# A change to a kernel

A Trainium2 kernel in raw Bass. Each change is traced through the code before it is run; then its result is given, and at the end why.

## The inputs

From the reference program:

~~~python
D_MODEL = 1024
BATCH = 1
SEQ = 512
DEPTH = 2
N_A_LAYERS = DEPTH // 2
N_B_LAYERS = DEPTH - N_A_LAYERS
PLE_DIM = 256
D_FF = 4 * D_MODEL
NORM_EPS = 1e-6
RWKV_HEAD = 64
RWKV_HEADS = D_MODEL // RWKV_HEAD
DECAY_LORA = max(32, int(round(D_MODEL ** 0.5 * 1.8 / 32)) * 32)
AAA_LORA = max(32, int(round(D_MODEL ** 0.5 * 1.8 / 32)) * 32)
GATE_LORA = max(32, int(round(0.6 * D_MODEL ** 0.8 / 32)) * 32)
GN_EPS = 64e-5
DIFF_HEAD = 64
DIFF_HEADS = D_MODEL // (2 * DIFF_HEAD)
DIFF_QK = DIFF_HEADS * 2 * DIFF_HEAD
DIFF_V = DIFF_HEADS * 2 * DIFF_HEAD
Q_BLOCK = 128
N_BUCKETS = 32
MAX_DIST = 128
kernel_name = "yoco_rwkv7_diffattn_hybrid"
_drawn_inputs = setup_inputs
def setup_inputs(seed: int = 0) -> dict:
    key = jax.random.key(seed)
    ks = iter(jax.random.split(key, 40))
    nrm = lambda shape, s: jax.random.normal(next(ks), shape, jnp.float32) * s
    uni = lambda shape, lo, hi: jax.random.uniform(next(ks), shape, jnp.float32, lo, hi)
    D, NA, NB = D_MODEL, N_A_LAYERS, N_B_LAYERS
    return {
        "x": nrm((BATCH, SEQ, D), 1.0),
        "p": nrm((DEPTH, BATCH, SEQ, PLE_DIM), 1.0),
        "norm_g": 1.0 + nrm((DEPTH, 3, D), 0.05),
        "mlp_w1": nrm((DEPTH, D, D_FF), D ** -0.5),
        "mlp_w2": nrm((DEPTH, D_FF, D), D_FF ** -0.5),
        "ple_w_up": nrm((DEPTH, PLE_DIM, D), PLE_DIM ** -0.5),
        "ple_w_gate": nrm((DEPTH, D, D), D ** -0.5),
        "rwkv_mix": uni((NA, 6, D), 0.0, 1.0),
        "rwkv_w_rkvo": nrm((NA, 4, D, D), D ** -0.5),
        "rwkv_w0": uni((NA, D), -4.0, 1.0),
        "rwkv_w1": nrm((NA, D, DECAY_LORA), D ** -0.5),
        "rwkv_w2": nrm((NA, DECAY_LORA, D), 0.5 * DECAY_LORA ** -0.5),
        "rwkv_a0": nrm((NA, D), 0.1),
        "rwkv_a1": nrm((NA, D, AAA_LORA), D ** -0.5),
        "rwkv_a2": nrm((NA, AAA_LORA, D), AAA_LORA ** -0.5),
        "rwkv_g1": nrm((NA, D, GATE_LORA), D ** -0.5),
        "rwkv_g2": nrm((NA, GATE_LORA, D), GATE_LORA ** -0.5),
        "rwkv_k_k": 0.85 + nrm((NA, D), 0.05),
        "rwkv_k_a": 1.0 + nrm((NA, D), 0.05),
        "rwkv_r_k": nrm((NA, RWKV_HEADS, RWKV_HEAD), 0.1),
        "rwkv_ln_w": 1.0 + nrm((NA, D), 0.05),
        "rwkv_ln_b": nrm((NA, D), 0.02),
        "kv_norm_g": 1.0 + nrm((D,), 0.05),
        "w_k_shared": nrm((D, DIFF_QK), D ** -0.5),
        "w_v_shared": nrm((D, DIFF_V), D ** -0.5),
        "k_norm_g": 1.0 + nrm((DIFF_HEAD,), 0.05),
        "diff_w_q": nrm((NB, D, DIFF_QK), D ** -0.5),
        "diff_q_norm_g": 1.0 + nrm((NB, DIFF_HEAD), 0.05),
        "diff_lam": nrm((NB, 4, DIFF_HEAD), 0.1),
        "diff_subln_g": 1.0 + nrm((NB, 2 * DIFF_HEAD), 0.05),
        "diff_w_o": nrm((NB, DIFF_V, D), DIFF_V ** -0.5),
        "rel_bias": nrm((N_BUCKETS, DIFF_HEADS), 0.5),
    }
def setup_inputs(seed=0):
    import zlib
    import numpy as np
    out = dict(_drawn_inputs(seed))
    spreads = {}
    factors = {'rwkv_w1': 2.931,
     'rwkv_w2': 2.918,
     'rwkv_a0': 2.71,
     'rwkv_k_k': 4.864,
     'rwkv_ln_b': 4.792,
     'kv_norm_g': 2.918,
     'k_norm_g': 5.953,
     'diff_q_norm_g': 5.622,
     'diff_lam': 7.351,
     'diff_subln_g': 3.316}
    for name, (base, spread) in spreads.items():
        noise = np.random.default_rng([zlib.crc32(name.encode()), seed]).standard_normal(out[name].shape)
        drawn = base * np.exp(spread * noise) if base else spread * noise
        out[name] = __import__('jax').numpy.asarray(drawn.astype(out[name].dtype))
    for name, factor in factors.items():
        out[name] = (out[name] * factor).astype(out[name].dtype)
    return out
~~~

## The kernel

This version passes the check below. Parts that the changes do not touch are left out, as marked.

~~~python
import math
from contextlib import ExitStack
import numpy as np
import concourse.bass as bass
from concourse import mybir
F32 = mybir.dt.float32
F32R = mybir.dt.float32r
ALU = mybir.AluOpType
ACT = mybir.ActivationFunctionType
AX = mybir.AxisListType
P = 128
D = 1024
S = 512
CT = D // P
TT = S // P
FF = 4 * D
PLE = 256
HD = 64
CH = 64
QUAD = 4
NQ = CT * S // (CH * QUAD)
BL = 32
HALF = NQ // 2
BUCKETS, MAX_DIST = 32, 128
LAMBDA_INIT = 0.8 - 0.6 * math.exp(-0.3)
KAPPA = math.exp(-0.5)
# ... lines 27 to 29 left out
 V_W0, V_A0, V_KK, V_KA, V_LNW, V_LNB, V_RK) = range(20)
NV = 20
MIX_R, MIX_W, MIX_K, MIX_V, MIX_A, MIX_G = range(6)
# ... lines 33 to 41 left out
C_END = C_SEG + S
# ... lines 43 to 79 left out
class Link:
# ... lines 81 to 86 left out
        self.eng.wait_ge(self.sem, self.n)
# ... lines 88 to 100 stand in the diff
          rwkv_w2, rwkv_a0, rwkv_a1, rwkv_a2, rwkv_g1, rwkv_g2, rwkv_k_k, rwkv_k_a, rwkv_r_k, rwkv_ln_w,
          rwkv_ln_b, kv_norm_g, w_k_shared, w_v_shared, k_norm_g, diff_w_q, diff_q_norm_g, diff_lam,
          diff_subln_g, diff_w_o, rel_bias, consts, out):
    bias_rows = nc.dram_tensor("bias_rows", [8, 640], F32, kind="Internal").ap()
    ctx = ExitStack()
    with ctx:
# ... lines 107 to 109 left out
        def at(name, offset, shape, dtype=F32):
            size = int(np.prod(shape[1:])) * 4
            assert offset + size <= slab_bytes, (name, offset, size)
            return nc.alloc_sbuf_tensor_at(name, shape, dtype, offset=base + offset)
        W_RAW, W_HI, W_LO, XH, XL, XX = 0, 16384, 32768, 49152, 65536, 81920
        ST, HIDH, HIDL, RSTD, TMP, CST = 98816, 180736, 186880, 193024, 195072, 203264
        wraw = at("wraw", W_RAW, [P, 2, 2048])
        whi = at("whi", W_HI, [P, 2, 2048], F32R)
        wlo = at("wlo", W_LO, [P, 2, 2048], F32R)
        xh = at("xh", XH, [P, CT, S], F32R)
        xl = at("xl", XL, [P, CT, S], F32R)
# ... lines 121 to 130 stand in the diff
        cst = at("cst", CST, [P, C_END])
        PV = at("PV", CST + 4 * C_END, [P, CT, NV])
        small = at("small", CST + 4 * C_END + 4 * CT * NV, [P, 224])
        x_ss, x_rms = small[:, 4:8], small[:, 112:116]
        hv = small[:, 0:4]
        omka = small[:, 12:20]
# ... lines 137 to 140 left out
        lamw = small[:, 108:112]
        subg = small[:, 160:161]
        qk_gain = small[:, 161:162]
        one_col = small[:, 184:217]
        St = at("St", ST, [P, 5, CT, S])
        LW, R_, K_, A_, V_ = range(5)
# ... lines 147 to 153 left out
        prep_a = at("prep_a", HIDH, [P, S])
        prep_b = at("prep_b", HIDL, [P, S])
# ... lines 156 to 181 left out
        KT = at("KT", ST, [P, CT, S])
# ... lines 183 to 196 left out
        pb = [ctx.enter_context(nc.psum_tensor(f"pb{i}", [P, S], F32)) for i in range(8)]
# ... lines 198 to 203 left out
        dg_a = cst[:, None, C_DGA:C_DGA + BL].to_broadcast([P, NB, BL])
# ... lines 205 to 211 stand in the diff
            x_unit kv_mm kv_ev bt_mm bt_ev lo_ev vz0 vz1 vb0 vb1 ks_mm ll_ev x5_mm xb_ev t5_mm tt_ev
# ... lines 213 to 224 left out
        def vec(c, v):
            return PV[:, c, v:v + 1]
        def block_rows(w, m2):
            return w.rearrange("(k p) n -> p k n", p=P)[:, :, bass.ds(m2 * 256, 256)]
# ... lines 229 to 251 left out
            return tmp[:, 2 + i % 2, :] if i < 14 else q_last[i - 14][:, :]
# ... lines 253 to 259 stand in the diff
                sp.dma_start(xtok[:, t, :], x[0, t * P:(t + 1) * P, :]).then_inc(s.x_in[t], 16)
            raw = (s.raw0, s.raw1)
            def slot_free(n):
                sp.wait_ge(s.w_lo, n - 1)
            def load(n, par, parts):
                for dst, src in parts:
                    sp.dma_start(dst, src).then_inc(raw[par], 16)
            r0 = wraw[:, 0, :]
            r1 = wraw[:, 1, :]
            def cols(r, w, k=CT):
                return r[:, 0:k * w].rearrange("p (k n) -> p k n", n=w)
            w1v = rwkv_w1[0].rearrange("(k p) n -> p k n", p=P)
# ... lines 272 to 281 stand in the diff
                        sp.wait_ge(s.w_lo, n0 + 2 * i + h - 1)
                        v = block_rows(w, 2 * i + h)
                        for q in range(2):
                            sp.dma_start(cols(wraw[:, (n0 + h) % 2, :], 256)[:, 4 * q:4 * q + 4, :],
                                         v[:, 4 * q:4 * q + 4, :]).then_inc(raw[(n0 + h) % 2], 16)
            def mlp(layer, n0):
                for half in range(2):
# ... lines 289 to 297 left out
                    with sp.Fori(0, 4) as i:
                        for h in range(2):
                            sp.wait_ge(s.w_lo, m0 + 2 * i + h - 1)
                            rows = mlp_w2[layer][half * 2048 + h * 1024:half * 2048 + (h + 1) * 1024, :]
                            v = block_rows(rows, i)
                            for q in range(2):
                                sp.dma_start(cols(wraw[:, (m0 + h) % 2, :], 256)[:, 4 * q:4 * q + 4, :],
                                             v[:, 4 * q:4 * q + 4, :]).then_inc(raw[(m0 + h) % 2], 16)
                    if half == 0:
                        sp.wait_ge(s.hid_rdy, 32 * layer + 16)
                        sp.dma_start(ptok[:, :, :], p[layer, 0].rearrange("(t p) d -> p t d", p=P)).then_inc(s.p_in, 16)
            def up(layer, n):
                slot_free(n)
# ... lines 311 to 317 stand in the diff
            sp.dma_start(gn_c[:, :], consts[:, C_CEN:C_HOT]).then_inc(s.gnc_in, 16)
            for k in range(2):
                sp.wait_ge(s.y_mm[k], HALF)
            for t in range(TT):
                sp.dma_start(xtok2[:, t, :], x[0, t * P:(t + 1) * P, :]).then_inc(s.x2_in, 16)
# ... lines 323 to 350 left out
        def _(pool):
# ... lines 352 to 360 left out
            def low(n, par, rng, first):
                pool.wait_ge(s.w_hi, n + 1)
                if not first:
                    pool.wait_ge(s.pe_step, 8 * (n - 1))
                if rng.stop == 2048:
                    front = slice(0, 1024)
                    pool.tensor_tensor(wlo[:, par, front], wraw[:, par, front], whi[:, par, front].bitcast(F32),
                                       ALU.subtract)
# ... lines 369 to 389 stand in the diff
# ... lines 390 to 438 left out
        def _(pe):
            mm = pe.matmul
            def three(o, n, w, xs, first, last):
                (wh, wl), (ah, al) = w, xs
                mm(o, wh, ah, start=first, stop=False)
                mm(o, wh, al, start=False, stop=False)
                return mm(o, wl, ah, start=False, stop=last)
            def wslice(par, c0):
                return whi[:, par, c0:c0 + P], wlo[:, par, c0:c0 + P]
            def xs(k):
                return xh[:, k, :], xl[:, k, :]
            pe.wait_ge(s.cst_in, 16)
            def input_turn(c, t):
                return mm(pb[c][:, t * P:(t + 1) * P], xtok[:, t, c * P:(c + 1) * P], rstd[:, t * P:(t + 1) * P],
# ... lines 453 to 468 stand in the diff
            ins.then_inc(s.x_tr, 1)
# ... lines 470 to 478 left out
            def shared_total_two():
                for m in range(2):
# ... lines 481 to 487 stand in the diff
                        pe.wait_ge(s.x_ready, x_base + k + 1)
# ... lines 489 to 523 stand in the diff
                    j = c % 4
                    mm(pb[4 + c // 4][32 * j:32 * j + 32, :], bones[:, 0:P:4], tmp[:, c % 2, :], start=True, stop=True)\
                        .then_inc(s.kk_ps, 1)
                return f
            def kk_spread(c):
                def f():
                    pe.wait_ge(s.kk_rs, 1 + c // 4)
                    if c >= 3:
                        pe.wait_ge(s.kn, KB_BEFORE[c])
                    r = slice(32 * (c % 4), 32 * (c % 4) + 32)
                    mm(pb[KB_BANK[c]][:, :], ex2[r, :], rstd[r, :], start=True, stop=True).then_inc(s.kb_ps, 1)
                return f
            def b_score(q):
                def f():
                    c0, t = units_of(q)
# ... lines 539 to 559 left out
            def two_scores(q):
                def f():
                    b_score(q)()
                    b_score(q + 1)()
                return f
            def kk_two(c):
                def f():
# ... lines 567 to 588 stand in the diff
# ... lines 589 to 603 left out
            def k_score(q, u):
                c0, t = units_of(q)
# ... lines 606 to 1095 left out
        def _(act):
            A = act.activation
            raw = (s.raw0, s.raw1)
# ... lines 1099 to 1101 left out
            for dst, src in ((vrows[0:6, :], norm_g.rearrange("a b n -> (a b) n")), (vrows[6:7, :], row(kv_norm_g)),
                             (vrows[7:13, :], rwkv_mix[0]), (vrows[13:14, :], rwkv_w0), (vrows[14:15, :], rwkv_a0),
# ... lines 1104 to 1111 stand in the diff
                if free is not None:
                    act.wait_ge(s.pe_step, free + k + 1)
                if gain is None:
                    A(xh[:, k, :], src, ACT.Copy).then_inc(s.x_hi, 1)
                else:
                    A(xh[:, k, :], src, ACT.Copy, scale=gain).then_inc(s.x_hi, 1)
# ... lines 1118 to 1122 left out
            for t in range(TT):
                act.wait_ge(s.x_in[t], 16)
                if t >= 2:
                    act.wait_ge(s.x_sq, t - 1)
                A(tmp[:, 2 * (t % 2):2 * (t % 2) + 2, :].rearrange("p a b -> p (a b)"), xtok[:, t, :], ACT.Square,
                  accum_out=x_ss[:, t:t + 1]).then_inc(s.x_sq, 1)
# ... lines 1129 to 1194 stand in the diff
                    act.wait_ge(s.kb_ps, 4)
                A(rstd[:, :], pb[4 + i][:, :], ACT.Sqrt, bias=eps_0).then_inc(s.kk_rt, 1)
            def decays(c):
                act.wait_ge(s.g_cum, 16)
                act.wait_ge(s.dec, 8)
                if 2 <= c < 6:
                    act.wait_ge(s.prep, c - 1)
                A(inverse_decay(c), St[:, R_, c, :], ACT.Exp, scale=KAPPA).then_inc(s.exps, 1)
                A(gC[:, c * 8:(c + 1) * 8], St[:, R_, c, CH - 1:S:CH], ACT.Exp, scale=-KAPPA).then_inc(s.exps, 1)
                act.wait_ge(s.exps, 3 * c + 2)
                A(St[:, R_, c, :], St[:, R_, c, :], ACT.Exp, scale=-KAPPA).then_inc(s.exps, 1)
            def raw_scores(q):
# ... lines 1207 to 1258 stand in the diff
                return t[:, :, :].rearrange("p u t -> p (u t)")
# ... lines 1260 to 1313 left out
            def square(c):
                if c == 0:
                    for x in range(2):
                        act.wait_ge(s.y_ev[x], NQ)
                    A(small[0:1, 180:181], small[0:1, 84:85], ACT.Sqrt)
                if c >= 4:
                    act.wait_ge(s.gn_ps, 1)
                A(y_square[c % 4], St[:, LW, c, :], ACT.Square).then_inc(s.gn_sq, 1)
# ... lines 1322 to 1361 left out
            def square(c, slot, src_sem, src_count):
                i = squares[0]
                squares[0] += 1
                act.wait_ge(src_sem, src_count)
                if i >= 2 and i not in (PE_SUMS, PE_SUMS + 1):
                    act.wait_ge(s.acc, added(i) if slot == 2 else added(i - 1))
                A(tmp[:, slot, :], X[:, c, 0:S], ACT.Square).then_inc(s.sq_rdy, 1)
# ... lines 1369 to 1544 left out
        def _(dve):
            link = Link(dve, s.vec_link)
            tt, stt, ts = dve.tensor_tensor, dve.scalar_tensor_tensor, dve.tensor_scalar
            dve.memset(eps_n, NORM_EPS).then_inc(s.vec_link, 1)
            dve.memset(eps_g, GN_EPS).then_inc(s.vec_link, 1)
            link.n = 2
# ... lines 1551 to 1582 stand in the diff
                for k in range(ahead):
                    mixed(k)
# ... lines 1585 to 1592 stand in the diff
                if z.stop:
# ... lines 1594 to 1601 stand in the diff
                for m, mix in ((0, MIX_W), (1, MIX_A)):
# ... lines 1603 to 1659 stand in the diff
                dve.reciprocal(rstd[:, :], rstd[:, :]).then_inc(s.kk_rs, 1)
            def prep(c):
                lw, k, a = (St[:, kind, c, :] for kind in (LW, K_, A_))
# ... lines 1663 to 1681 left out
            def r_tiles(b):
                dve.wait_ge(s.pe_step, 8 * (N_R + b + 1))
                for m in range(2):
                    c = 2 * b + m
                    dve.wait_ge(s.exps, 3 * c + 3)
# ... lines 1687 to 1693 stand in the diff
# ... lines 1694 to 1698 left out
# ... lines 1699 to 1705 stand in the diff
                prep(c)
            dve.wait_ge(s.prep, 8)
            dve.wait_ge(s.vec_link, link.n)
# ... lines 1709 to 2081 left out
~~~

## The check

Each version is built for the chip and then run in the instruction-level simulator with its race detector on. The run must end, and the outputs must be finite and agree with the reference within bounds. A version can fail by a data race, a semaphore race, a deadlock, NaN or inf, wrong values, a read of memory that it has not written, or a refusal by the build. The simulator fills memory that was never written with NaN and refuses most reads of bytes that still belong to an earlier tile.

## Change 1, to the kernel above

~~~diff
--- before.py
+++ after.py
@@ -88,13 +88,13 @@
     def __call__(self, ins):
         self.mark(ins)
         self.wait()
-N_W1, N_A1, N_G1, N_WA2, N_K, N_R, N_V, N_G2, N_WO = 0, 1, 2, 3, 4, 8, 12, 16, 17
+N_OLD, N_NEW, N_K0, N_K1, N_G1, N_WA2, N_K2, N_K3, N_R, N_V, N_G2, N_WO = 0, 1, 2, 3, 4, 5, 6, 7, 8, 12, 16, 17
 L_MLP = (21, 74)
 N_KS, N_VS, N_Q, N_DO = 58, 62, 66, 70
 N_ALL = 111
-X_W, X_A, X_G, X_K, X_R, X_V, X_Y, X_M0, X_P0, X_KV, X_Q, X_O, X_M1, X_P1 = (8 * i for i in range(14))
+X_H, X_K, X_G, X_R, X_V, X_Y, X_M0, X_P0, X_KV, X_Q, X_O, X_M1, X_P1 = (8 * i for i in range(13))
 PE_SUMS = 22
-DX_POOL = 5
+H_ACT, H_DVE = (0, 1, 3, 5, 7), (2, 4, 6)
 def added(i):
     return i if i <= PE_SUMS else max(PE_SUMS, i - 2)
 def trunk(nc, x, p, norm_g, mlp_w1, mlp_w2, ple_w_up, ple_w_gate, rwkv_mix, rwkv_w_rkvo, rwkv_w0, rwkv_w1,
@@ -121,10 +121,14 @@
         X = at("X", XX, [P, CT, S + 4])
         lora_h = at("lora_h", HIDH, [P, 3, S], F32R)
         lora_l = at("lora_l", HIDL, [P, 3, S], F32R)
-        rate_h = at("rate_h", ST + 2 * 16384 + 4 * 2048, [P, S], F32R)
-        rate_l = at("rate_l", ST + 2 * 16384 + 5 * 2048, [P, S], F32R)
-        wa_raw = at("wa_raw", ST + 16384 + 6 * 2048, [P, 1024])
-        wa_h = at("wa_h", ST + 2 * 16384 + 2 * 2048, [P, 1024], F32R)
+        lora_f = at("lora_f", HIDL, [P, 3, S])
+        hh = at("hh", ST, [P, CT, S + 4], F32R)
+        hl = at("hl", ST + 16512, [P, CT, S + 4], F32R)
+        h_edge = [at(f"h_edge{k}", ST + 16512 * k, [P, CT, S + 4])[:, :, 0:4] for k in range(2)]
+        rate_h = at("rate_h", ST + 3 * 16384 + 6 * 2048, [P, S], F32R)
+        rate_l = at("rate_l", ST + 3 * 16384 + 7 * 2048, [P, S], F32R)
+        wa_raw = at("wa_raw", ST + 3 * 16384 + 4 * 2048, [P, 1024])
+        wa_h = at("wa_h", ST + 2 * 16384 + 4 * 2048, [P, 1024], F32R)
         wa_l = at("wa_l", ST + 2 * 16384 + 6 * 2048, [P, 1024], F32R)
         rstd = at("rstd", RSTD, [P, S])
         tmp = at("tmp", TMP, [P, 4, S])
@@ -205,7 +209,7 @@
         dg_b = cst[:, None, C_DGB:C_DGB + BL].to_broadcast([P, NB, BL])
         tri_r = cst[:, None, C_TRS + CH:C_TRS + 2 * CH].to_broadcast([P, QUAD, CH])
         names = """gnc_in raw0 raw1 w_hi w_lo pe_step cst_in cst2_in x_in0 x_in1 x_in2 x_in3 rows_in hrows_in x2_in p_in lam_in hot_in
-            rel_in bvec_out strip_in out_st x_tr x_sq x_rt x_rs x_dg dx par_tr par_ev small_set gains lam_s lam_e
+            rel_in bvec_out strip_in out_st x_tr x_sq x_rt x_rs x_dg dx par_tr par_ev small_set edge_set w_sub gains lam_s lam_e
             h_ready h_act wa_in x_edge mix_b x_hi x_ready dx_v acc norm_ps norm_rt dense_a dense_v act_link vec_link pool_link
             w_mix lora_hi lora_rdy g_cum dec exps kk_sq kk_ps kk_rt kk_rs kb_ps kn prep
             bs_mm nl_raw nl_mask inv_ld inv_lk inv_d tdg
@@ -253,7 +257,9 @@
         def inverse_decay(c):
             return (prep_a, prep_b)[c % 2][:, :] if c < 6 else St[:, V_, c, :]
         def mix_place(i, k):
-            return k % 4 if i != 4 else 2 + k % 2
+            return 2 + k % 2 if i == 3 else k % 4
+        def h_made(k):
+            return (s.h_act, H_ACT.index(k) + 1) if k in H_ACT else (s.h_ready, H_DVE.index(k) + 1)
         @block.sync
         def _(sp):
             for t in range(TT):
@@ -272,10 +278,23 @@
             a1v = rwkv_a1[0].rearrange("(k p) n -> p k n", p=P)
             g1v = rwkv_g1[0].rearrange("(k p) n -> p k n", p=P)
             load(0, 0, [(cols(r0, P)[:, :, 0:64], w1v), (cols(r0, P)[:, :, 64:128], a1v)])
-            load(2, 1, [(cols(r1, 256)[:, :, 0:128], g1v[:, :, 0:128]),
-                        (cols(r1, 256)[:, :, 128:256], g1v[:, :, 32:160])])
+            def quarter(w, m2, par):
+                for q in range(2):
+                    sp.dma_start(cols(wraw[:, par, :], 256)[:, 4 * q:4 * q + 4, :],
+                                 block_rows(w, m2)[:, 4 * q:4 * q + 4, :]).then_inc(raw[par], 16)
+            key_w = rwkv_w_rkvo[0, 1]
+            quarter(key_w, 0, 1)
             sp.dma_start(wa_raw[0:64, :], rwkv_w2[0]).then_inc(s.wa_in, 16)
             sp.dma_start(wa_raw[64:128, :], rwkv_a2[0]).then_inc(s.wa_in, 16)
+            sp.wait_ge(s.w_lo, N_NEW + 1)
+            quarter(key_w, 1, 0)
+            sp.wait_ge(s.w_lo, N_K0 + 1)
+            load(N_G1, 1, [(cols(r1, 256)[:, :, 0:128], g1v[:, :, 0:128]),
+                           (cols(r1, 256)[:, :, 128:256], g1v[:, :, 32:160])])
+            sp.wait_ge(s.w_lo, N_K1 + 1)
+            quarter(key_w, 2, 0)
+            sp.wait_ge(s.w_lo, N_G1 + 1)
+            quarter(key_w, 3, 1)
             def square(w, n0):
                 with sp.Fori(0, 2) as i:
                     for h in range(2):
@@ -311,7 +330,6 @@
                 v = ple_w_up[layer].rearrange("(k p) n -> p k n", p=P)
                 dst = cols(wraw[:, n % 2, :], 1024, 2)
                 load(n, n % 2, [(dst[:, k:k + 1, :], v[:, k:k + 1, :]) for k in range(2)])
-            square(rwkv_w_rkvo[0, 1], N_K)
             square(rwkv_w_rkvo[0, 0], N_R)
             square(rwkv_w_rkvo[0, 2], N_V)
             sp.wait_ge(s.bt_mm, HALF // 2)
@@ -369,21 +387,23 @@
                     rng = slice(1024, 2048)
                 pool.tensor_tensor(wlo[:, par, rng], wraw[:, par, rng], whi[:, par, rng].bitcast(F32),
                                    ALU.subtract).then_inc(s.w_lo, 1)
-            low(0, 0, slice(0, 1024), True)
-            for k in range(DX_POOL):
-                pool.wait_ge(s.h_act if k % 2 else s.h_ready, k // 2 + 1)
-                if k == 0:
-                    pool.wait_ge(s.x_edge, 1)
+            pool.wait_ge(s.w_mix, 2)
+            pool.tensor_tensor(wraw[:, 0, 0:1024], wraw[:, 0, 0:1024], wraw[:, 0, 1024:2048], ALU.subtract).then_inc(s.w_sub, 1)
+            pool.wait_ge(s.x_edge, 1)
+            for k in range(CT):
+                pool.wait_ge(*h_made(k))
                 pool.tensor_tensor(St[:, V_, k, :], X[:, k, 3:3 + S], X[:, k, 4:4 + S], ALU.subtract).then_inc(s.dx, 1)
             def lows(n0, n1):
                 assert (n1 - n0) % 2 == 0
                 with pool.Fori(0, (n1 - n0) // 2) as i:
                     for h in range(2):
                         low(n0 + 2 * i + h, (n0 + h) % 2, slice(0, 2048), False)
-            pool.wait_ge(s.w_lo, N_K + 1)
-            pool.wait_ge(s.pe_step, 24)
-            low(N_K + 1, 1, slice(0, 2048), True)
-            lows(N_K + 2, N_V + 4)
+            pool.wait_ge(s.w_lo, N_WA2 + 1)
+            pool.wait_ge(s.pe_step, 8 * (N_K1 + 1))
+            low(N_K2, 0, slice(0, 2048), True)
+            pool.wait_ge(s.pe_step, 8 * (N_G1 + 1))
+            low(N_K3, 1, slice(0, 2048), True)
+            lows(N_R, N_V + 4)
             link = Link(pool, s.pool_link)
             pool.wait_ge(s.pe_step, 8 * N_G2)
             pool.tensor_copy(Xc[:, :, BL:CH], cst[:, None, C_QUAR:C_QUAR + BL].to_broadcast([P, QUAD, BL])).then_inc(s.x_unit, 1)
@@ -453,16 +473,16 @@
                           start=True, stop=True)
             for t in range(TT):
                 pe.wait_ge(s.x_dg, t + 1)
-                if t == 2:
+                for c in range(CT - 1):
+                    ins = input_turn(c, t)
+                    if t == TT - 1:
+                        ins.then_inc(s.x_tr, 1)
+                if t == TT - 2:
                     pe.wait_ge(s.rows_in, 160)
                     for k in range(CT):
                         pe.transpose(pb[7][:, k * NV:(k + 1) * NV], vrows[:, k * P:(k + 1) * P], ident[0:NV, 0:NV])
                     pe.wait_ge(s.hrows_in, 80)
                     pe.transpose(pb[7][:, CT * NV:CT * NV + 3], hrows[:, :], ident[0:3, 0:3]).then_inc(s.par_tr, 1)
-                for c in range(CT - 1):
-                    ins = input_turn(c, t)
-                    if t == TT - 1:
-                        ins.then_inc(s.x_tr, 1)
             pe.wait_ge(s.par_ev, 2)
             for t in range(TT):
                 ins = input_turn(CT - 1, t)
@@ -481,7 +501,7 @@
                     pe.wait_ge(s.sq_rdy, PE_SUMS + m + 1)
                     ins = mm(pb[4][:, :], ones, tmp[:, m, :], start=False, stop=m == 1)
                 ins.then_inc(s.norm_ps, 1)
-            def dense_block(n, par, pair, width=2, x_base=None, hook=None, rows=None):
+            def dense_block(n, par, pair, width=2, x_base=None, hook=None, src=xs):
                 pe.wait_ge(s.w_lo, n + 1)
                 for k in range(CT):
                     if x_base is not None:
@@ -489,35 +509,27 @@
                     if hook and k in hook:
                         hook[k]()
                     for m in range(width):
-                        ins = three(pb[2 * pair + m][:, :], n, wslice(par, k * P * width + m * P), xs(k),
+                        ins = three(pb[2 * pair + m][:, :], n, wslice(par, k * P * width + m * P), src(k),
                                     k == 0, k == CT - 1)
                     ins.then_inc(s.pe_step, 1)
-            pe.wait_ge(s.h_ready, 2)
-            pe.wait_ge(s.x_ready, 3)
-            for n, x_base in ((N_W1, X_W), (N_A1, X_A)):
+            def h_and_prev(c0):
+                return lambda k: (hh[:, k, c0:c0 + S], hl[:, k, c0:c0 + S])
+            pe.wait_ge(*h_made(0))
+            for n, c0 in ((N_OLD, 3), (N_NEW, 4)):
                 pe.wait_ge(s.w_lo, n + 1)
                 for k in range(CT):
-                    pe.wait_ge(s.x_ready, x_base + k + 1)
-                    three(pb[2][:, :], n, wslice(0, 1024 * n + k * P), xs(k), n == N_W1 and k == 0, n == N_A1 and k == CT - 1)\
-                        .then_inc(s.pe_step, 1)
-            pe.wait_ge(s.h_act, 1)
-            dense_block(2, 1, 0, 2, X_G)
-            pe.wait_ge(s.w_lo, 4)
-            pe.wait_ge(s.lora_rdy, 4)
-            for g in range(8):
-                if g == 0:
-                    pe.wait_ge(s.dense_a, 2)
-                elif g == 1:
-                    pe.wait_ge(s.dense_a, 4)
-                else:
-                    pe.wait_ge(s.dense_a, 4 + 2 * (g - 1))
-                pair = 1 - g % 2
-                low_rank = (lora_h[:, 0, :], lora_l[:, 0, :]) if g < 4 else (rate_h[:, :], rate_l[:, :])
-                for m in range(2):
-                    c = (2 * g + m) % 8
-                    w = (wa_h[:, c * P:(c + 1) * P], wa_l[:, c * P:(c + 1) * P])
-                    ins = three(pb[2 * pair + m][:, :], 3, w, low_rank, True, True)
-                ins.then_inc(s.pe_step, 1)
+                    pe.wait_ge(s.x_ready, X_H + k + 1)
+                    three(pb[0][:, :], n, wslice(0, 1024 * (1 - n) + k * P), h_and_prev(c0)(k), n == N_OLD and k == 0,
+                          n == N_NEW and k == CT - 1).then_inc(s.pe_step, 1)
+            for k in (4, 5):
+                pe.wait_ge(*h_made(k))
+            dense_block(N_K0, 1, 2, 2, X_K)
+            for k in (2, 3):
+                pe.wait_ge(*h_made(k))
+            dense_block(N_K1, 0, 1)
+            pe.wait_ge(s.dense_a, 2)
+            pe.wait_ge(*h_made(1))
+            dense_block(N_G1, 1, 0, 2, X_G, None, h_and_prev(4))
             def kk_total(c):
                 def f():
                     pe.wait_ge(s.kk_sq, c + 1)
@@ -567,22 +579,35 @@
                     kk_spread(c)()
                     kk_spread(c + 1)()
                 return f
-            hooks = {1: {3: kk_total(0), 4: kk_total(1)}, 2: {3: kk_total(2), 4: kk_total(3)},
-                     3: {3: kk_total(4), 4: kk_total(5)}, 4: {4: kk_total(6), 5: kk_total(7), 6: kk_spread(0), 7: kk_two(1)},
-                     5: {5: kk_spread(3)}, 8: {7: kk_spread(4)},
-                     9: {1: two_scores(0), 2: kk_spread(5), 3: two_scores(2), 4: kk_spread(6), 5: two_scores(4),
-                         6: kk_spread(7), 7: two_scores(6)}, 11: {5: two_scores(8)}}
-            for t in range(12):
+            pe.wait_ge(s.w_lo, N_WA2 + 1)
+            pe.wait_ge(s.lora_rdy, 4)
+            for g in range(8):
+                pe.wait_ge(s.dense_a, 6 + 2 * g)
+                if g in (4, 5):
+                    kk_total(g - 4)()
+                pair = 1 - g % 2
+                low_rank = (lora_h[:, 0, :], lora_l[:, 0, :]) if g < 4 else (rate_h[:, :], rate_l[:, :])
+                for m in range(2):
+                    c = (2 * g + m) % 8
+                    w = (wa_h[:, c * P:(c + 1) * P], wa_l[:, c * P:(c + 1) * P])
+                    ins = three(pb[2 * pair + m][:, :], N_WA2, w, low_rank, True, True)
+                ins.then_inc(s.pe_step, 1)
+            pe.wait_ge(s.dense_a, 22)
+            dense_block(N_K2, 0, 1, 2, None, {5: kk_total(2), 6: kk_total(3)})
+            pe.wait_ge(s.dense_a, 24)
+            dense_block(N_K3, 1, 0)
+            hooks = {0: {2: kk_total(4), 3: kk_total(5), 6: kk_total(6), 7: kk_total(7)},
+                     1: {1: kk_spread(0), 2: kk_two(1), 6: kk_spread(3)}, 4: {7: kk_spread(4)},
+                     5: {1: two_scores(0), 2: kk_spread(5), 3: two_scores(2), 5: two_scores(4), 6: kk_spread(6), 7: two_scores(6)},
+                     6: {2: kk_spread(7)}, 7: {5: two_scores(8)}}
+            for t in range(8):
                 if t < 2:
-                    pe.wait_ge(s.dense_a, 18 + 2 * t)
+                    pe.wait_ge(s.dense_a, 26 + 2 * t)
                 elif t < 6:
-                    pe.wait_ge(s.dense_a, 20 + 2 * (t - 1))
-                elif t < 10:
-                    pe.wait_ge(s.dense_v, 2 * (t - 5))
+                    pe.wait_ge(s.dense_v, 2 * (t - 1))
                 else:
-                    pe.wait_ge(s.dense_a, 28 + 2 * (t - 9))
-                dense_block(N_K + t, t % 2, 1 - t % 2, 2, {0: X_K, 4: X_R, 8: X_V}.get(t),
-                            hooks.get(t))
+                    pe.wait_ge(s.dense_a, 28 + 2 * (t - 5))
+                dense_block(N_R + t, t % 2, 1 - t % 2, 2, {0: X_R, 4: X_V}.get(t), hooks.get(t))
             pe.wait_ge(s.prep, CT)
             pe.wait_ge(s.dense_v, 8)
             def unit(h):
@@ -1104,8 +1129,8 @@
                              (vrows[15:16, :], rwkv_k_k), (vrows[16:17, :], rwkv_k_a), (vrows[17:18, :], rwkv_ln_w),
                              (vrows[18:19, :], rwkv_ln_b), (vrows[19:20, :], rwkv_r_k.rearrange("o h n -> o (h n)"))):
                 act.dma_start(dst, src).then_inc(s.rows_in, 16)
-            def high(n, par, steps=None):
-                act.wait_ge(raw[par], 16 * (n - par))
+            def high(n, par, steps=None, loads=None):
+                act.wait_ge(raw[par], 16 * (n - par) if loads is None else loads)
                 act.wait_ge(s.pe_step, 8 * (n - 1) if steps is None else steps)
                 A(whi[:, par, :], wraw[:, par, :], ACT.Copy).then_inc(s.w_hi, 1)
             def split_high(k, src, gain, free):
@@ -1129,66 +1154,90 @@
                 act.wait_ge(s.x_sq, t + 1)
                 A(x_rms[:, t:t + 1], x_ss[:, t:t + 1], ACT.Sqrt, bias=eps_n, scale=1.0 / D).then_inc(s.x_rt, 1)
             act.wait_ge(s.par_ev, 1)
-            for c in range(CT):
+            def h_high(c):
                 act.wait_ge(s.x_tr, c + 1)
-                A(xh[:, c, :], pb[c][:, :], ACT.Copy, scale=vec(c, V_N00)).then_inc(s.x_hi, 1)
-                if c % 2:
-                    A(X[:, c, 4:4 + S], pb[c][:, :], ACT.Copy, scale=vec(c, V_N00)).then_inc(s.h_act, 1)
-                if c == 1:
-                    act.wait_ge(s.raw0, 32)
-                    A(whi[:, 0, 0:1024], wraw[:, 0, 0:1024], ACT.Copy).then_inc(s.w_hi, 1)
+                A(hh[:, c, 4:4 + S], pb[c][:, :], ACT.Copy, scale=vec(c, V_N00)).then_inc(s.x_hi, 1)
+            def h_copy(c):
+                act.wait_ge(s.x_ready, X_H + c + 1)
+                A(X[:, c, 4:4 + S], pb[c][:, :], ACT.Copy, scale=vec(c, V_N00)).then_inc(s.h_act, 1)
+            h_high(0)
+            h_high(1)
             act.wait_ge(s.w_mix, 2)
             A(whi[:, 0, 1024:2048], wraw[:, 0, 1024:2048], ACT.Copy).then_inc(s.w_hi, 1)
-            for k in range(CT):
-                act.wait_ge(s.dx, k + 1 if k < DX_POOL else DX_POOL)
-                if k >= DX_POOL:
-                    act.wait_ge(s.dx_v, k - DX_POOL + 1)
-                split_high(k, St[:, V_, k, :], None, 0)
-                if k == 3:
-                    act.wait_ge(s.raw1, 32)
-                    A(whi[:, 1, :], wraw[:, 1, :], ACT.Copy).then_inc(s.w_hi, 1)
-            act.wait_ge(s.wa_in, 32)
-            A(wa_h[:, :], wa_raw[:, :], ACT.Copy).then_inc(s.w_hi, 1)
-            def mix_high(i, k, free):
-                act.wait_ge(s.mix_b, 8 * (i - 2) + k + 1)
-                split_high(k, tmp[:, mix_place(i, k), :], None, free)
+            h_copy(0)
+            for c in range(2, CT):
+                h_high(c)
+            act.wait_ge(s.w_sub, 1)
+            A(whi[:, 0, 0:1024], wraw[:, 0, 0:1024], ACT.Copy).then_inc(s.w_hi, 1)
+            h_copy(1)
+            h_copy(3)
+            high(N_K0, 1, 0, 32)
+            h_copy(5)
+            h_copy(7)
+            def mix_high(i, k, free, dst=xh[:, :, :]):
+                act.wait_ge(s.mix_b, 8 * (i - 1) + k + 1)
+                if free is not None:
+                    act.wait_ge(s.pe_step, free + k + 1)
+                A(dst[:, k, :], tmp[:, mix_place(i, k), :], ACT.Copy).then_inc(s.x_hi, 1)
             def mixes(i, free):
                 for k in range(CT):
                     mix_high(i, k, free)
-            mixes(2, 8 * 1)
+            def key_taken(b, n):
+                act.wait_ge(s.pe_step, 8 * (n + 1))
+                for m in range(2):
+                    A(St[:, K_, 2 * b + m, :], pb[(4, 2, 2, 0)[b] + m][:, :], ACT.Copy).then_inc(s.dense_a, 1)
+            def kk_square(c):
+                if c >= 2:
+                    act.wait_ge(s.kk_ps, c - 1)
+                else:
+                    act.wait_ge(s.x_ready, X_G + CT)
+                act.wait_ge(s.dense_a, (2, 2, 2, 2, 20, 20, 20, 20)[c] + c + 1)
+                A(tmp[:, c % 2, :], St[:, K_, c, :], ACT.Square, scale=vec(c, V_KK)).then_inc(s.kk_sq, 1)
+            for k in range(CT):
+                mix_high(1, k, None)
+                if k == 4:
+                    high(N_K1, 0, 16, 64)
             act.wait_ge(s.pe_step, 16)
-            A(rstd[0:64, :], pb[2][0:64, :], ACT.Tanh).then_inc(s.dense_a, 1)
-            A(rstd[64:128, :], pb[2][64:128, :], ACT.Copy).then_inc(s.dense_a, 1)
-            act.wait_ge(s.dense_a, 2)
-            for dst, r, z in ((lora_h[:, 0, :], slice(0, 64), slice(64, 128)), (rate_h[:, :], slice(64, 128), slice(0, 64))):
-                A(dst[r], rstd[r, :], ACT.Copy).then_inc(s.lora_hi, 1)
-                A(dst[z], rstd[z, :], ACT.Copy, scale=0.0).then_inc(s.lora_hi, 1)
-            act.wait_ge(s.pe_step, 24)
+            A(rstd[0:64, :], pb[0][0:64, :], ACT.Tanh).then_inc(s.dense_a, 1)
+            A(rstd[64:128, :], pb[0][64:128, :], ACT.Copy).then_inc(s.dense_a, 1)
+            for k in range(CT):
+                if k == 2:
+                    high(N_G1, 1, 24, 64)
+                if k == 5:
+                    act.wait_ge(s.dense_a, 2)
+                    for dst, r, z in ((lora_h[:, 0, :], slice(0, 64), slice(64, 128)), (rate_h[:, :], slice(64, 128), slice(0, 64))):
+                        A(dst[r], rstd[r, :], ACT.Copy).then_inc(s.lora_hi, 1)
+                        A(dst[z], rstd[z, :], ACT.Copy, scale=0.0).then_inc(s.lora_hi, 1)
+                mix_high(2, k, None, hh[:, :, 4:4 + S])
+            key_taken(0, N_K0)
+            kk_square(0)
+            kk_square(1)
+            act.wait_ge(s.wa_in, 32)
+            A(wa_h[:, :], wa_raw[:, :], ACT.Copy).then_inc(s.w_hi, 1)
+            key_taken(1, N_K1)
+            high(N_K2, 0, 32)
+            A(small[0:1, 180:181], small[0:1, 84:85], ACT.Sigmoid)
+            act.wait_ge(s.pe_step, 8 * (N_G1 + 1))
             for m in range(2):
-                A(St[:, K_, m, :], pb[m][:, :], ACT.Sigmoid).then_inc(s.dense_a, 1)
-            act.wait_ge(s.dense_a, 3)
-            A(lora_h[:, 1, :], St[:, K_, 0, :], ACT.Copy).then_inc(s.lora_hi, 1)
-            act.wait_ge(s.dense_a, 4)
-            A(lora_h[0:96, 2, :], St[0:96, K_, 1, :], ACT.Copy, scale=0.0).then_inc(s.lora_hi, 1)
-            A(lora_h[96:128, 2, :], St[96:128, K_, 1, :], ACT.Copy).then_inc(s.lora_hi, 1)
-            high(4, 0, 16)
+                A(lora_f[:, 1 + m, :], pb[m][:, :], ACT.Sigmoid).then_inc(s.dense_a, 1)
             for g in range(8):
-                act.wait_ge(s.pe_step, 24 + g + 1)
+                act.wait_ge(s.pe_step, 8 * N_WA2 + g + 1)
                 for m in range(2):
                     c = (2 * g + m) % 8
                     kind, bias = (LW, V_W0) if g < 4 else (A_, V_A0)
                     A(St[:, kind, c, :], pb[2 * (1 - g % 2) + m][:, :], ACT.Sigmoid, bias=vec(c, bias))\
                         .then_inc(s.dense_a, 1)
-                mix_high(3, g, 8 * 2)
-            high(5, 1, 24)
+            high(N_K3, 1, 40)
+            act.wait_ge(s.dense_a, 8)
+            act.wait_ge(s.lam_s, 1)
+            A(lora_h[:, 1, :], lora_f[:, 1, :], ACT.Copy).then_inc(s.lora_hi, 1)
+            A(lora_h[0:96, 2, :], lora_f[0:96, 2, :], ACT.Copy, scale=0.0).then_inc(s.lora_hi, 1)
+            A(lora_h[96:128, 2, :], lora_f[96:128, 2, :], ACT.Copy).then_inc(s.lora_hi, 1)
+            kk_square(2)
+            kk_square(3)
             def decay_before(c):
                 act.wait_ge(s.g_cum, 2 * c + 2)
-                A(St[:, LW, c, :], (prep_a, prep_b)[c % 2][:, :], ACT.Exp, scale=-KAPPA).then_inc(s.dec, 1)
-            def kk_square(c):
-                if c >= 2:
-                    act.wait_ge(s.kk_ps, c - 1)
-                act.wait_ge(s.dense_a, 20 + c + 1)
-                A(tmp[:, c % 2, :], St[:, K_, c, :], ACT.Square, scale=vec(c, V_KK)).then_inc(s.kk_sq, 1)
+                A(St[:, LW, c, :], St[:, LW, c, :], ACT.Exp, scale=-KAPPA).then_inc(s.dec, 1)
             def kk_root(i):
                 act.wait_ge(s.kk_ps, 4 * i + 4)
                 if i:
@@ -1207,52 +1256,53 @@
                 act.wait_ge(s.bs_mm, q + 1)
                 A(NL[q // HALF][:, QUAD * (q % HALF):QUAD * (q % HALF + 1), :].rearrange("p u t -> p (u t)"),
                   pb[score_bank(q)][:, :], ACT.Copy).then_inc(s.nl_raw, 1)
-            for t in range(12):
-                n = N_K + t
-                if t == 9:
+            A(lamw[:, 2:4], lamw[:, 0:2], ACT.Exp).then_inc(s.lam_e, 1)
+            for c in range(CT):
+                decay_before(c)
+            key_taken(2, N_K2)
+            for k in range(CT):
+                mix_high(3, k, 8 * N_K3)
+                if k == 1:
+                    high(N_R, 0)
+                elif k == 4:
+                    kk_square(4)
+                    kk_square(5)
+                elif k == 5:
+                    key_taken(3, N_K3)
+                elif k == 6:
+                    high(N_R + 1, 1)
+            kk_square(6)
+            kk_square(7)
+            kk_root(0)
+            decays(0)
+            decays(1)
+            for t in range(8):
+                n = N_R + t
+                if t == 5:
                     act.wait_ge(s.prep, QUAD)
                     act.wait_ge(s.dense_v, QUAD)
                     act.wait_ge(s.x_ready, X_V + CT)
-                if t == 9:
                     for m in range(HALF):
                         raw_scores(m)
                 if t == 3:
-                    kk_root(0)
-                    mixes(4, 8 * (N_K + 3))
-                if t == 7:
-                    mixes(5, 8 * (N_R + 3))
-                if t < 4 or t >= 8:
-                    kind, c = (K_, 2 * t) if t < 4 else (V_, 2 * (t - 8))
-                    if t == 11:
+                    mixes(4, 8 * (N_R + 3))
+                if t >= 4:
+                    c = 2 * (t - 4)
+                    if t == 7:
                         act.wait_ge(s.prep, CT)
                     act.wait_ge(s.pe_step, 8 * (n + 1))
                     for m in range(2):
-                        A(St[:, kind, c + m, :], pb[2 * (1 - t % 2) + m][:, :], ACT.Copy).then_inc(s.dense_a, 1)
-                if t < 4:
-                    kk_square(2 * t)
-                    kk_square(2 * t + 1)
+                        A(St[:, V_, c + m, :], pb[2 * (1 - t % 2) + m][:, :], ACT.Copy).then_inc(s.dense_a, 1)
                 if n + 2 < N_G2:
                     high(n + 2, t % 2)
-                if t < 4:
-                    if t == 0:
-                        act.wait_ge(s.lam_s, 1)
-                        A(lamw[:, 2:4], lamw[:, 0:2], ACT.Exp).then_inc(s.lam_e, 1)
-                        for c in range(5):
-                            decay_before(c)
-                    if t == 1:
-                        for c in range(5, CT):
-                            decay_before(c)
-                    if t == 3:
-                        decays(0)
-                        decays(1)
-                elif t == 4:
+                if t == 0:
                     decays(2)
                     decays(3)
-                elif t == 5:
+                elif t == 1:
                     kk_root(1)
                     decays(4)
                     decays(5)
-                elif t == 7:
+                elif t == 3:
                     decays(6)
                     decays(7)
             def flat(t):
@@ -1551,32 +1601,33 @@
             dve.wait_ge(s.vec_link, 2)
             dve.memset(eps_0, 0.0).then_inc(s.small_set, 1)
             dve.memset(X[:, :, 0:4], 0.0).then_inc(s.x_edge, 1)
+            for k in range(2):
+                dve.memset(h_edge[k], 0.0).then_inc(s.edge_set, 1)
             link(dve.memset(one_col, 0.0))
             link(dve.memset(one_col[:, 1:2], 1.0))
             dve.wait_ge(s.cst_in, 16)
             for t in range(TT):
-                if t == 3:
-                    dve.wait_ge(s.par_tr, 1)
-                    dve.tensor_copy(PV[:, :, :], pb[7][:, 0:CT * NV].rearrange("p (c v) -> p c v", v=NV)).then_inc(s.par_ev, 1)
-                    dve.tensor_copy(hv[:, 0:3], pb[7][:, CT * NV:CT * NV + 3]).then_inc(s.par_ev, 1)
                 dve.wait_ge(s.x_rt, t + 1)
                 dve.reciprocal(x_rms[:, t:t + 1], x_rms[:, t:t + 1]).then_inc(s.x_rs, 1)
                 dve.wait_ge(s.x_rs, t + 1)
                 ts(rstd[:, t * P:(t + 1) * P], ident, x_rms[:, t:t + 1], None, ALU.mult).then_inc(s.x_dg, 1)
+            dve.wait_ge(s.par_tr, 1)
+            dve.tensor_copy(PV[:, :, :], pb[7][:, 0:CT * NV].rearrange("p (c v) -> p c v", v=NV)).then_inc(s.par_ev, 1)
+            dve.tensor_copy(hv[:, 0:3], pb[7][:, CT * NV:CT * NV + 3]).then_inc(s.par_ev, 1)
             dve.wait_ge(s.par_ev, 2)
-            link(ts(omka, PV[:, :, V_KA], -1.0, 1.0, ALU.mult, ALU.add))
-            link(ts(qk_gain, hv[:, 1:2], HD ** -0.5, hv[:, 0:1], ALU.mult, ALU.mult))
-            link(ts(subg, hv[:, 2:3], 1.0 - LAMBDA_INIT, None, ALU.mult))
             def norm_finish(i):
                 dve.wait_ge(s.norm_rt, i)
                 link(dve.reciprocal(rstd[:, :], rstd[:, :]))
             def low(k, src, n):
                 dve.wait_ge(s.x_hi, n + 1)
                 tt(xl[:, k, :], src, xh[:, k, :].bitcast(F32), ALU.subtract).then_inc(s.x_ready, 1)
-            def mixes(i, mix):
-                ahead = 2 if i != 4 else 1
+            def mixes(i, mix, dst=(xh[:, :, :], xl[:, :, :]), weights=None):
+                ahead = 1 if i == 3 else 2
+                high, rest = dst
                 def mixed(k):
-                    if k >= 2 * ahead or i > 2:
+                    if i == 1:
+                        dve.wait_ge(s.dx, k + 1)
+                    if k >= 2 * ahead or i > 1:
                         dve.wait_ge(s.x_ready, 8 * i + max(k - 2 * ahead, -1) + 1)
                     stt(tmp[:, mix_place(i, k), :], St[:, V_, k, :], vec(k, V_MIX + mix), X[:, k, 4:4 + S], ALU.mult, ALU.add)\
                         .then_inc(s.mix_b, 1)
@@ -1585,8 +1636,11 @@
                 for k in range(CT):
                     if k + ahead < CT:
                         mixed(k + ahead)
-                    dve.wait_ge(s.mix_b, 8 * (i - 2) + k + 1)
-                    low(k, tmp[:, mix_place(i, k), :], 8 * i + k)
+                    dve.wait_ge(s.mix_b, 8 * (i - 1) + k + 1)
+                    dve.wait_ge(s.x_hi, 8 * i + k + 1)
+                    tt(rest[:, k, :], tmp[:, mix_place(i, k), :], high[:, k, :].bitcast(F32), ALU.subtract).then_inc(s.x_ready, 1)
+                    if k == 3 and weights:
+                        weights()
             def lora_low(dst, high, src, r):
                 z = slice(64, 128) if r == slice(0, 64) else slice(0, r.start)
                 tt(dst[r], src[r], high[r].bitcast(F32), ALU.subtract).then_inc(s.lora_rdy, 1)
@@ -1594,8 +1648,8 @@
                     ts(dst[z], src[z], 0.0, None, ALU.mult).then_inc(s.lora_rdy, 1)
             def weight_low(n, dst, src, high):
                 dve.wait_ge(s.w_hi, n + 1)
-                if n == 1:
-                    dve.wait_ge(s.w_lo, 1)
+                if n in (N_K1, N_G1):
+                    dve.wait_ge(s.pe_step, 16 if n == N_K1 else 24)
                 tt(dst, src, high.bitcast(F32), ALU.subtract).then_inc(s.w_lo, 1)
             def weight_mixes():
                 dve.wait_ge(s.raw0, 32)
@@ -1603,57 +1657,41 @@
                     w, mixed = (wraw[:, 0, 1024 * j:1024 * j + 1024].rearrange("p (k c) -> p k c", c=P)[:, :, 64 * m:64 * m + 64]
                                 for j in range(2))
                     tt(mixed, w, PV[:, :, V_MIX + mix:V_MIX + mix + 1].to_broadcast([P, CT, 64]), ALU.mult).then_inc(s.w_mix, 1)
+            weight_mixes()
+            dve.wait_ge(s.edge_set, 2)
             for k in range(CT):
-                if k % 2:
-                    dve.wait_ge(s.h_act, k // 2 + 1)
-                else:
-                    dve.wait_ge(s.x_hi, k + 1)
+                dve.wait_ge(s.x_hi, k + 1)
+                stt(hl[:, k, 4:4 + S], pb[k][:, :], vec(k, V_N00), hh[:, k, 4:4 + S].bitcast(F32), ALU.mult, ALU.subtract)\
+                    .then_inc(s.x_ready, 1)
+                if k in H_DVE:
                     ts(X[:, k, 4:4 + S], pb[k][:, :], vec(k, V_N00), None, ALU.mult).then_inc(s.h_ready, 1)
-                stt(xl[:, k, :], pb[k][:, :], vec(k, V_N00), xh[:, k, :].bitcast(F32), ALU.mult, ALU.subtract).then_inc(s.x_ready, 1)
-                if k == 3:
-                    weight_mixes()
-            for k in range(DX_POOL, CT):
-                if k % 2:
-                    dve.wait_ge(s.h_act, k // 2 + 1)
-                else:
-                    dve.wait_ge(s.h_ready, k // 2 + 1)
-                tt(St[:, V_, k, :], X[:, k, 3:3 + S], X[:, k, 4:4 + S], ALU.subtract).then_inc(s.dx_v, 1)
-            weight_low(1, wlo[:, 0, 1024:2048], wraw[:, 0, 1024:2048], whi[:, 0, 1024:2048])
-            for k in range(CT):
-                if k < DX_POOL:
-                    dve.wait_ge(s.dx, k + 1)
-                else:
-                    dve.wait_ge(s.dx_v, k - DX_POOL + 1)
-                low(k, St[:, V_, k, :], CT + k)
-                if k == 4:
-                    weight_low(2, wlo[:, 1, :], wraw[:, 1, :], whi[:, 1, :])
-            weight_low(3, wa_l[:, :], wa_raw[:, :], wa_h[:, :])
+                if k == 1:
+                    weight_low(N_OLD, wlo[:, 0, 1024:2048], wraw[:, 0, 1024:2048], whi[:, 0, 1024:2048])
+                if k == CT - 1:
+                    weight_low(N_NEW, wlo[:, 0, 0:1024], wraw[:, 0, 0:1024], whi[:, 0, 0:1024])
+            weight_low(N_K0, wlo[:, 1, :], wraw[:, 1, :], whi[:, 1, :])
+            mixes(1, MIX_K)
+            weight_low(N_K1, wlo[:, 0, :], wraw[:, 0, :], whi[:, 0, :])
+            link(ts(omka, PV[:, :, V_KA], -1.0, 1.0, ALU.mult, ALU.add))
+            link(ts(qk_gain, hv[:, 1:2], HD ** -0.5, hv[:, 0:1], ALU.mult, ALU.mult))
+            link(ts(subg, hv[:, 2:3], 1.0 - LAMBDA_INIT, None, ALU.mult))
+            mixes(2, MIX_G, (hh[:, :, 4:4 + S], hl[:, :, 4:4 + S]),
+                  lambda: weight_low(N_G1, wlo[:, 1, :], wraw[:, 1, :], whi[:, 1, :]))
+            dve.wait_ge(s.lora_hi, 4)
+            lora_low(lora_l[:, 0, :], lora_h[:, 0, :], rstd[:, :], slice(0, 64))
+            lora_low(rate_l[:, :], rate_h[:, :], rstd[:, :], slice(64, 128))
+            weight_low(N_WA2, wa_l[:, :], wa_raw[:, :], wa_h[:, :])
             dve.wait_ge(s.lam_in, 16)
             link(tt(lrow[:, 0:2, :], lrow[:, 0:4:2, :], lrow[:, 1:4:2, :], ALU.mult))
             dve.tensor_reduce(lamw[:, 0:2], lrow[:, 0:2, :], AX.X, ALU.add).then_inc(s.lam_s, 1)
-            mixes(2, MIX_G)
-            dve.wait_ge(s.lora_hi, 4)
-            lora_low(lora_l[:, 0, :], lora_h[:, 0, :], rstd[:, :], slice(0, 64))
-            lora_low(rate_l[:, :], rate_h[:, :], rstd[:, :], slice(64, 128))
-            dve.wait_ge(s.lora_hi, 5)
-            lora_low(lora_l[:, 1, :], lora_h[:, 1, :], St[:, K_, 0, :], slice(0, 128))
-            dve.wait_ge(s.lora_hi, 7)
-            lora_low(lora_l[:, 2, :], lora_h[:, 2, :], St[:, K_, 1, :], slice(96, 128))
-            dve.wait_ge(s.pe_step, 16)
-            weight_low(4, wlo[:, 0, :], wraw[:, 0, :], whi[:, 0, :])
-            mixes(3, MIX_K)
             def log_decays(c):
                 if c == 0:
                     dve.wait_ge(s.cst2_in, 16)
-                    dve.wait_ge(s.lora_rdy, 7)
-                    dve.wait_ge(s.pe_step, 8 * N_K)
-                dve.wait_ge(s.dense_a, 4 + c + 1)
+                dve.wait_ge(s.dense_a, 8 + c + 1)
                 dve.tensor_tensor_scan(St[:, R_, c, :], cst[:, C_SEG:C_SEG + S], St[:, LW, c, :], 0.0, ALU.mult, ALU.add)\
                     .then_inc(s.g_cum, 1)
                 dve.wait_ge(s.g_cum, 2 * c + 1)
-                if c >= 2:
-                    dve.wait_ge(s.dec, c - 1)
-                tt((prep_a, prep_b)[c % 2][:, :], St[:, R_, c, :], St[:, LW, c, :], ALU.subtract).then_inc(s.g_cum, 1)
+                tt(St[:, LW, c, :], St[:, R_, c, :], St[:, LW, c, :], ALU.subtract).then_inc(s.g_cum, 1)
             def kk_invert(i):
                 dve.wait_ge(s.kk_rt, i + 1)
                 link(ts(rstd[:, :], rstd[:, :], 1e-12, None, ALU.max))
@@ -1687,7 +1725,11 @@
                     tt(St[:, R_, c, :], St[:, R_, c, :], pb[2 * (1 - b % 2) + m][:, :], ALU.mult).then_inc(s.dense_v, 1)
             for c in range(CT):
                 log_decays(c)
-            mixes(4, MIX_R)
+            dve.wait_ge(s.lora_hi, 5)
+            lora_low(lora_l[:, 1, :], lora_h[:, 1, :], lora_f[:, 1, :], slice(0, 128))
+            dve.wait_ge(s.lora_hi, 7)
+            lora_low(lora_l[:, 2, :], lora_h[:, 2, :], lora_f[:, 2, :], slice(96, 128))
+            mixes(3, MIX_R)
             dve.wait_ge(s.lam_e, 1)
             link(tt(lamf, lamw[:, 2:3], lamw[:, 3:4], ALU.subtract))
             link(ts(lamf, lamf, LAMBDA_INIT, None, ALU.add))
@@ -1699,7 +1741,7 @@
             r_tiles(1)
             prep(3)
             r_tiles(2)
-            mixes(5, MIX_V)
+            mixes(4, MIX_V)
             kk_invert(1)
             r_tiles(3)
             for c in range(QUAD, CT):
~~~

### Trace

1. The diff, in order.
- Constants: load numbers are renamed (N_OLD 0, N_NEW 1, N_K0 2, N_K1 3, N_G1 4, N_WA2 5, N_K2 6, N_K3 7). The activation bases become X_H 0, X_K 8, X_G 16, X_R 24, X_V 32.
- Buffers: `hh`, `hl`, `h_edge`, `lora_f` are new; `rate_*`, `wa_raw`, `wa_h` move inside St.
- Semaphores: `edge_set`, `w_sub` are new; `mix_place` changes and `h_made` is new.
- SP: key quarters are loaded around the G1 load.
- Pool: subtracts weights in wraw slot 0, makes all eight dx, starts its lows at N_K2.
- PE: parameter transposes move; N_OLD/N_NEW go to pb[0], K0 to pb[4..5], K1 to pb[2..3], G1 to pb[0..1] from hh/hl; then WA2, K2, K3, R, V.
- ACT: h_high/h_copy, mix_high with a destination, key_taken, decays in a new order.
- DVE: edges, hl, mixes with a destination, in-place LW.

2. Prologue. Could the moved parameter transposes cycle? PE waits `x_dg` 1..4, which needs only the x_rt chain. DVE waits `par_tr` after its loop, then increments `par_ev` twice; PE waits for 2 before writing pb[7] with column block 7. ACT waits `par_ev` 1 before h_high. No cycle.

3. First projection. DVE `weight_mixes()` waits raw0 32 and gives w_mix 2. ACT copies the upper half (w_hi 1). Pool subtracts (w_sub 1), then ACT copies the lower half (w_hi 2). DVE makes w_lo 1 after k=1 and w_lo 2 after k=7. DVE k=1 needs x_hi 2, made by `h_high(1)` before ACT waits on w_mix. `h_copy(0)` waits x_ready 1, made by DVE k=0. At k=7 DVE waits x_hi 8, and ACT has no wait on a later DVE step before that. It closes without deadlock.
PE N_OLD uses offset 1024 (mixed weights) with columns 3:515 (the previous token). N_NEW uses offset 0 (w minus mixed) with 4:516. The algebra equals h·w + (prev−h)·mix·w. The edges are zeroed in columns 0:4, with `edge_set` 2 waited by DVE before the first x_ready, so column 3 is written before PE reads.

4. PSUM banks. N_OLD writes pb[0] after `h_made(0)` = h_act 1 and x_ready 1, so both of its readers are done. K0 writes pb[4], pb[5] after h_ready 2 and h_act 4 (index 3 in H_ACT), plus x_ready 16. K1 writes pb[2], pb[3] after h_ready 1 and h_act 3. G1 writes pb[0], pb[1] after dense_a 2 and h_act 2. Each closes.

5. Raw loads. raw1: K quarter 0 gives 32, G1 gives 64, K3 gives 96. `high(N_K0,1,0,32)`, `high(N_G1,1,24,64)` and `high(N_K3,1,40)` with 16·(7−1)=96 agree. raw0: 32, 64, 96; K1 waits 64 and K2 waits 16·6=96. Each reload waits for the slot's w_lo count first. Closed.

6. Addresses of the new buffers, relative to ST. `hh` has 8·516·4 = 16512 bytes: 0..16512. `hl` starts at 16512 and ends at 33024. St has 16384 bytes per kind: LW 0, R_ 16384, K_ 32768, A_ 49152, V_ 65536. So hl runs 256 bytes into K_. Row 7 of hl starts at 16512 + 7·2064 = 30960, so K_ begins at its element (32768−30960)/4 = 452. Thus `hl[:,7,452:516]` and `St[:,K_,0,0:64]` are the same bytes. Who orders these two names?

7. Accesses to those bytes, early part. DVE writes hl row 7 in the k=7 trip of its first loop; PE reads it in N_OLD/N_NEW, done by pe_step 16. The second write comes from `mixes(2, MIX_G, (hh..., hl[:, :, 4:4+S]))`: at k=7 `dve.wait_ge(s.x_hi, 24)`, then `tt(rest[:, 7, :], ...)` with x_ready 24. PE reads it in `dense_block(N_G1, 1, 0, 2, X_G, None, h_and_prev(4))` at k=7, where pe_step goes 39 to 40.

8. ACT side. Its k loop ends with `mix_high(2, 7, ...)`, x_hi 24. Next is `key_taken(0, N_K0)`: `act.wait_ge(s.pe_step, 24)`, then m=0 `A(St[:, K_, 0, :], pb[4]...)`. pe_step 24 means K0 is done; it says nothing about x_ready 24 or pe_step 40. Does an earlier ACT wait imply DVE's row-7 write? That write itself waits for the x_hi immediately in front of key_taken, so no earlier ACT wait can cover it. The wait `act.wait_ge(s.x_ready, X_G + CT)` stands in `kk_square(0)`, behind key_taken, and protects only tmp. Nothing orders the ACT write against the DVE write.

9. Does PE order its read against that write? Before G1, PE waits dense_a 2, which the Tanh and Copy into rstd already give; key_taken makes 3 and 4. w_lo 5 comes from DVE after `high(N_G1)`, earlier on ACT than key_taken. x_ready 24 comes from DVE. So PE's read of hl row 7 at columns 452..515 is also unordered with the ACT write of key channel block 0. ACT later waits `8 * (N_G1 + 1)`=40, but only after the write. The engines run independently, as the Trainium skill's overview states, and unsynchronised access to shared memory is a hazard.

10. Could values alone survive? If ACT writes last, G1's residual for the last 64 tokens of block 7 holds whole key values. If DVE writes last, the first 64 tokens of key block 0 become tiny residuals. Either order damages data, but the race is met at the accesses.

11. hh overlaps R_ by 128 bytes; R_ is first written by the scans after dense_a 9, which follows WA2's first group and so G1's end. LW is written after pe_step 41, past hh's last read. `wa_h` (K_ rows 4,5) and `wa_l` (rows 6,7) are read by WA2; `key_taken(2)` waits pe_step 56, past that. `rate_*` and `wa_raw` sit in A_ rows 4..7; A_ rows 4,5 are written at g=6, after wa_raw's last read behind w_lo 6. Row 6 is written at g=7 after pe_step 48, once rate_h is read. These close.

12. Ranking. The prologue and first projections hold by the printed waits, with no cycle found. The first fault is the 256-byte overlap of `hl` and `St[:, K_, 0]`: the ACT write in `key_taken(0, N_K0)` is unordered with DVE's row-7 write and with PE's G1 read, on every schedule. The forecast is a data race in SBUF. Whether the build accepts the F32 memset under an F32R operand is not decided by the printed lines.

Verdict before the run: it fails with a data race (chance of passing: 4 in 100).

### Result

The version read memory that it had not written, or went out of bounds.

~~~text
RuntimeError: Attempt to read data for sbuf tensor hh_58 (id: 16) accessed memory that's potentially conflicting with
  - h_edge0_60 (line 113, 
~~~

## Trying a fix

The message refuses a read of `hh` because some of its bytes belong to `h_edge0`; it is cut inside that entry, so further conflicts are not shown. `h_edge` makes a second tensor at `ST + 16512 * k`, and DVE's memset writes columns 0:4 of each row under that name. N_OLD reads `hh[:, k, 3:515]` through `h_and_prev(3)`: column 3 belongs to `h_edge0`, the other 511 to `hh`. `hl` has the same slip with `h_edge1`. Step 3 ordered the edge write but passed over its owner. The zeros must be written as `hh` and `hl`; a product by 0.0 of X's zeroed edge gives them through an F32R output, as `lora_low` already does. Steps 6 to 9 found another ownership fault, `key_taken(0, N_K0)` over `hl` row 7; its wait must cover G1.

~~~diff
--- before.py
+++ after.py
@@ -125,5 +125,4 @@
         hh = at("hh", ST, [P, CT, S + 4], F32R)
         hl = at("hl", ST + 16512, [P, CT, S + 4], F32R)
-        h_edge = [at(f"h_edge{k}", ST + 16512 * k, [P, CT, S + 4])[:, :, 0:4] for k in range(2)]
         rate_h = at("rate_h", ST + 3 * 16384 + 6 * 2048, [P, S], F32R)
         rate_l = at("rate_l", ST + 3 * 16384 + 7 * 2048, [P, S], F32R)
@@ -1210,5 +1209,5 @@
                         A(dst[z], rstd[z, :], ACT.Copy, scale=0.0).then_inc(s.lora_hi, 1)
                 mix_high(2, k, None, hh[:, :, 4:4 + S])
-            key_taken(0, N_K0)
+            key_taken(0, N_G1)
             kk_square(0)
             kk_square(1)
@@ -1602,6 +1601,7 @@
             dve.memset(eps_0, 0.0).then_inc(s.small_set, 1)
             dve.memset(X[:, :, 0:4], 0.0).then_inc(s.x_edge, 1)
-            for k in range(2):
-                dve.memset(h_edge[k], 0.0).then_inc(s.edge_set, 1)
+            dve.wait_ge(s.x_edge, 1)
+            for edge in (hh, hl):
+                ts(edge[:, :, 0:4], X[:, :, 0:4], 0.0, None, ALU.mult).then_inc(s.edge_set, 1)
             link(dve.memset(one_col, 0.0))
             link(dve.memset(one_col[:, 1:2], 1.0))
~~~

Every byte that N_OLD reads now belongs to `hh` or `hl`, and `edge_set` still reaches 2 before the first `x_ready`. The first key copy waits for `pe_step` 40, after PE's last read of `hl` row 7. G1 needs `dense_a` 2, `w_lo` 5 and `x_ready` 24, all independent of that copy, so no cycle appears. No count changes. The risk is a later fault in the long reordered part, whose lines the first run never reached. Chance of passing: 66 in 100.

The patched version passed the check.

The run confirms the combined patch; neither of its two parts (the edge zeros, the key copy's wait) was tested alone, and the patched version was not run on a chip. The edge part writes the same zeros under another name, so by the code it quiets the check and mends nothing that a chip would meet. "another ownership fault" should read a data race; waiting for `pe_step` 40 closes it. That gives up the overlap of both first key copies with G1, though only block 0's copy shares bytes with `hl`. Placing `hh` and `hl` 256 bytes lower could spare it, if left-out lines leave free the 384 bytes between `X` and `ST`.

## Why change 1 failed

The rule comes from the check and the message: in most reads, this one among them, bytes must be read under the name that last wrote them. Before the change, W1 and A1 read `xh` and `xl` without a shift, in columns written under those names, and Pool read X's zeroed edge under `X`.

The edge bytes already held zero, and `dve.wait_ge(s.edge_set, 2)` came before the first x_ready that PE waits for, so by the code a chip would read correct zeros there.

The trace in hindsight. Step 3 fell short where it concluded "so column 3 is written before PE reads." That settles time and value, but not the name: it took a write through an alias for a write of `hh`.

Step 4 misstates one wait: before its first write to pb[4], K0 waits only x_ready 9 at k=0, and x_ready 16 is the wait at k=7. Its conclusion stands, because N_NEW has already waited x_ready 8, which covers the `hl` reads of those banks.

Steps 6 to 9 recount correctly, and the code bears out their race. Step 10 overstates the damage: if the ACT write lands after DVE's write and also after PE's k=7 read, neither the residual that PE reads nor the key values are harmed. The race remains in that order too. It lies later than the N_OLD read, so step 12 ranked it first wrongly. The printed part of the message does not report it.

Step 12 left the F32 memset under an F32R operand open. The build got past it, because the failure came at a simulated read.

To carry over. When a change writes part of a buffer through a second tensor that overlaps it, find the reads that include those bytes and check that each uses the name that last wrote them, apart from checking the semaphores. Rank faults by which access comes first in the run.
